# A change to a kernel

A Trainium2 kernel in raw Bass. Each change is traced through the code before it is run; then its result is given, and at the end why.

## The inputs

From the reference program:

~~~python
D_MODEL = 1024
BATCH = 1
SEQ = 512
DEPTH = 2
DEC_BATCH = 8
DEC_SEQ = 8
PAST_LEN = 2048
PAGE_SIZE = 128
N_A_LAYERS = DEPTH // 2
N_B_LAYERS = DEPTH - N_A_LAYERS
GROUP_SIZE = 16
N_GROUPS = D_MODEL // GROUP_SIZE
STATE_DIM = 64
HEAD_DIM = 64
N_Q_HEADS = D_MODEL // HEAD_DIM
N_KV_HEADS = max(1, N_Q_HEADS // 8)
Q_PER_KV = N_Q_HEADS // N_KV_HEADS
WINDOW = 128
WIN_BUF = min(WINDOW, PAST_LEN)
ATTN_SCALE = 1.0 / math.sqrt(HEAD_DIM)
PEER_HEADS = 8
N_KEYS = 128
N_EXPERTS = N_KEYS * N_KEYS
PEER_TOPK = 16
PEER_DKEY = 256
PEER_DHALF = PEER_DKEY // 2
PEER_BLOCK = 128
EPS = 1e-5
kernel_name = 'yoco_s5_swa_sink_peer_step'
~~~

The reference program's inputs, by name, type and shape:

~~~text
x_prompt: float32 [1, 512, 1024]
x_sample: float32 [8, 8, 1024]
state_ssm_re: float32 [1, 8, 64, 64]
state_ssm_im: float32 [1, 8, 64, 64]
cache_k_win: float32 [8, 128, 2, 64]
cache_v_win: float32 [8, 128, 2, 64]
norm_mix: float32 [2, 1024]
norm_ffn: float32 [2, 1024]
norm_kv: float32 [1024]
norm_final: float32 [1024]
ssm_lam_re: float32 [1, 64, 64]
ssm_lam_im: float32 [1, 64, 64]
ssm_log_dt: float32 [1, 64]
ssm_b_re: float32 [1, 64, 64, 16]
ssm_b_im: float32 [1, 64, 64, 16]
ssm_c_re: float32 [1, 64, 16, 64]
ssm_c_im: float32 [1, 64, 16, 64]
ssm_d: float32 [1, 1024]
ssm_w_glu: float32 [1, 1024, 2048]
w_kv: float32 [1024, 256]
w_q: float32 [1, 1024, 1024]
attn_sinks: float32 [1, 16]
w_o: float32 [1, 1024, 1024]
peer_w_q: float32 [2, 1024, 2048]
peer_sub_keys: float32 [2, 8, 2, 128, 128]
peer_u: float32 [2, 16384, 1024]
peer_v: float32 [2, 16384, 1024]
~~~

## The kernel

This version passes the check below. Parts that the changes do not touch are left out, as marked.

~~~python
from contextlib import ExitStack
import concourse.bass as bass
from concourse import mybir
ALU = mybir.AluOpType
ACT = mybir.ActivationFunctionType
AX = mybir.AxisListType
F32 = mybir.dt.float32
BF16 = mybir.dt.bfloat16
I32 = mybir.dt.int32
U32 = mybir.dt.uint32
P = 128
D = 1024
KT = D // P
SEQ, NSEQ, STEPS = 512, 8, 8
TOK = SEQ + NSEQ * STEPS
FULL = SEQ // P
TILES = FULL + 1
LAST = TOK - SEQ
Q = 8
CH = SEQ // Q
NC = CH + NSEQ
# ... lines 22 to 24 left out
HEADS, NKEY, TOPK = 8, 128, 16
QH, KVH, HD = 16, 2, 64
QPK = QH // KVH
WIDE = P + LAST
# ... lines 29 to 35 left out
        self.eng, self.sem, self.n = eng, sem, 0
# ... lines 37 to 45 left out
        self.eng, self.sem, self.n = eng, sem, 0
# ... lines 47 to 56 left out
PAIR_ORDER = (0, 1, 2, 3, 3, 0, 1, 2)
# ... lines 58 to 60 left out
        self.layer, self.group, self.pair, self.tile, self.i = layer, group, pair, tile, i
# ... lines 62 to 70 left out
    for layer in range(2):
# ... lines 72 to 77 left out
SLOT = all_slots()
# ... lines 79 to 89 left out
GLU_STEP = {at: n for n, at in enumerate(GLU_AT)}
# ... lines 91 to 103 left out
    return slice(0, P if q in (24, 25) else 2 * P + LAST * (q // 8 % 2))
# ... lines 105 to 108 left out
        self.tensor, self.scalar, self.vector, self.bank = {}, {}, {}, {}
        self.at = 0
# ... lines 111 to 121 left out
        self.bank[name] = len(self.bank) % 2, len(self.bank) // 2
        self.at = max(self.at, earliest)
# ... lines 124 to 133 left out
    for half in range(2):
# ... lines 135 to 137 left out
    at = TOPK * slot + 1
# ... lines 139 to 149 left out
    return start + len(steps), {i: plan.put(plan.scalar, total + 2 + n, (name + "scale", tile, i))
                                for n, i in enumerate(steps)}
def attend(plan, group):
# ... lines 153 to 155 left out
    if group == 0:
# ... lines 157 to 162 left out
        kt = plan.by_scalar(("kt", 0), 1, kv + 2)
# ... lines 164 to 166 left out
    else:
# ... lines 168 to 171 left out
        kt = plan.by_scalar(("kt", 2), 1, kv + 2)
# ... lines 173 to 195 left out
    for g in range(2):
# ... lines 197 to 199 left out
        if group and g == 0:
# ... lines 201 to 206 left out
            _, scores = softmax_steps(plan, "s", FULL, range(4), peak + 2, free + 2)
# ... lines 208 to 214 left out
        for half in range(2):
# ... lines 216 to 241 left out
def build(nc, io):
    with ExitStack() as ctx:
        def sb(name, shape, dt=F32):
            return ctx.enter_context(nc.sbuf_tensor(name, shape, dt))
        def sem(name):
            return ctx.enter_context(nc.semaphore(name))
# ... lines 248 to 279 left out
        H = area(38400, TILES, D)
# ... lines 281 to 291 left out
        XNA = area(35328, 2, D)
        GAIN = area(37376, D)
        WQ = area(43520, KT, 4 * P)
        KEYS = area(47616, 2, 4, NKEY)
        XTA = area(48640, KT, 2 * P)
        QTS = area(50688, 2, 2, 2 * P + LAST)
        SC = area(51968, 2, NKEY)
        KVN = area(7680, 2 * P)
        MASK = area(7936, 2 * P)
        W = area(13824, KT, D)
        PROBS = W.rearrange("p (t a h) (i n) -> p t a h i n", t=2, a=KVH, h=2, n=P)
        WKV = area(22016, KT, 2 * P)
# ... lines 304 to 308 left out
        GCOL = area(28352, 2, KT)
# ... lines 310 to 330 left out
        rt = sb("rt", [P, TILES, 4])
        ident = sb("ident", [P, P])
# ... lines 333 to 355 left out
        ps = ctx.enter_context(nc.psum_tensor("ps", [P, 8, 512], F32))
# ... lines 357 to 365 left out
        ends_copied, glu_late_in, c_paired = sem("ends_copied"), sem("glu_late_in"), sem("c_paired")
        k_copied, k_kept, pair_cleared = sem("k_copied"), sem("k_kept"), sem("pair_cleared")
        within_ready, within_copied, y_added = sem("within_ready"), sem("within_copied"), sem("y_added")
        turned, turned_out = sem("turned"), sem("turned_out")
        skip_scaled, states_placed = sem("skip_scaled"), sem("states_placed")
        skip_made, k_in, k_ready = sem("skip_made"), [sem(f"k_in{half}") for half in range(2)], sem("k_ready")
        v_ready, v_act = sem("v_ready"), sem("v_act")
        scanned, y_ready, y_out = sem("scanned"), sem("y_ready"), sem("y_out")
# ... lines 374 to 379 stand in the diff
        wqa_in, wkv_in, buf_in, win_out = sem("wqa_in"), sem("wkv_in"), sem("buf_in"), sem("win_out")
        wo_in, mask_in, smask_in, gcol_in = sem("wo_in"), sem("mask_in"), sem("smask_in"), sem("gcol_in")
        y_ready2, y_stored = sem("y_ready2"), sem("y_stored")
        last_ms, last_root = sem("last_ms"), sem("last_root")
        ms_ready, root_ready, x_ready = sem("ms_ready"), sem("root_ready"), sem("x_ready")
        xt_ready, xt_copied, x_cur = sem("xt_ready"), sem("xt_copied"), sem("x_cur")
        turned_q, turned_q_copied = sem("turned_q"), sem("turned_q_copied")
        sc_ready, sc_copied, halved = sem("sc_ready"), sem("sc_copied"), sem("halved")
# ... lines 388 to 413 left out
        def turned_x(tile):
            return XTA if tile < 2 else XTB
# ... lines 416 to 423 left out
        def x_of(n):
            tile = n % TILES
            if tile < 2:
                return tile, XNA[:, tile, :], XTA[:, :, tile * P:(tile + 1) * P]
            at = (tile - 2) * P
            return tile, XNB[:, tile - 2, :], XTB[:, :, at:at + (LAST if tile == FULL else P)]
        def x_rows(tile):
            return XNA[:, tile, :] if tile < 2 else XNB[:, tile - 2, :]
        def columns(tile):
            at = tile % 2 * P if tile < FULL else 2 * P
            return slice(at, at + (P if tile < FULL else LAST))
# ... lines 435 to 439 left out
        def v_copy(copy, r, pairs, ri, g2):
# ... lines 441 to 446 left out
            return copy(dst, src)
        def z_copy(copy, r):
            kt, half = r // 2, r % 2
            steps = slice(4 * half, 4 * half + 4)
            src = ps[:, r % 2, 0:4 * NC].rearrange("p (s c) -> p s c", c=NC)
            copy(ZT[:, kt, 0:SEQ].rearrange("p (a i s) -> p s i a", i=Q, s=Q)[:, steps],
# ... lines 453 to 464 left out
        def _(sp):
# ... lines 466 to 472 left out
            sp.dma_start(ident[:, :], io["ident"]).then_inc(ident_in, 16)
# ... lines 474 to 494 left out
            sp.wait_ge(z_ready, 2 * KT)
            sp.dma_start(WGLU[:, 0:4, :], glu[:, 4:8, :]).then_inc(glu_late_in, 16)
            sp.dma_start(H[:, 0:FULL, :], io["x"][0:SEQ, :].rearrange("(t p) d -> p t d", p=P)).then_inc(h_in, 16)
            sp.dma_start(H[0:LAST, FULL, :], io["x"][SEQ:TOK, :]).then_inc(h_in, 16)
            sp.dma_start(iota[:, :], io["iota"]).then_inc(iota_in, 16)
            sp.dma_start(GAIN, io["gains"][2:3, :].partition_broadcast(P)).then_inc(router_gain_in, 16)
            sp.dma_start(sinks[:, :], io["sinks"]).then_inc(sinks_in, 16)
            def load_pair(n):
                layer, m = n // 8, PAIR_ORDER[n % 8]
# ... lines 504 to 508 left out
                if n % 8 != 4:
                    sp.dma_start(WQ, wq[:, :, 4 * P * m:4 * P * (m + 1)]).then_inc(wq_in, 16)
                sp.dma_start(KEYS[:, n % 2, :, :], io["keys"][layer][:, 4 * m:4 * m + 4, :]).then_inc(wq_in, 16)
# ... lines 512 to 517 left out
            sp.wait_ge(mixed, 8)
            sp.dma_start(H[LAST:P, FULL, :], H[0:LAST, FULL, :]).then_inc(twice, 16)
# ... lines 520 to 526 left out
            sp.wait_ge(x_ready, TILES)
            sp.dma_start(GAIN, io["gains"][3:4, :].partition_broadcast(P)).then_inc(router_gain_in, 16)
# ... lines 529 to 556 left out
            sp.dma_start(H[LAST:P, FULL, :], H[0:LAST, FULL, :]).then_inc(twice, 16)
            sp.dma_start(GAINF, io["gains"][5:6, :].partition_broadcast(P)).then_inc(gainf_in, 16)
            load_pair(13)
            def store(t):
                n = P if t < FULL else LAST
                sp.wait_ge(y_ready2, FINALS.index(t) + 1)
                sp.dma_start(io["y"][t * P:t * P + n, :], H[0:n, t, :]).then_inc(y_stored, 16)
# ... lines 564 to 573 left out
        def _(dve):
            c = Chain(dve, s_dve)
            def mul(out, a, b):
                return dve.tensor_tensor(out, a, b, ALU.mult)
# ... lines 578 to 616 left out
            dve.tensor_scalar(w[:, 4, :], w[:, 4, :], -1.0, PI / 2, ALU.mult, ALU.add).then_inc(angles, 1)
            c(mul(w[:, 8, :], lr, dt))
            exact_exp(mag, w[:, 8, :])
            def spread_of_x(step):
# ... lines 621 to 625 left out
                else:
# ... lines 627 to 631 left out
                    mul(r, r, t).then_inc(spread, 1)
# ... lines 633 to 661 left out
            dve.engine_nop().then_inc(bb_ready, 1)
            n = Q - 1
            tE = TMP[:, 0:PAIRS * n * GS].rearrange("p (q s j) -> p q s j", s=n, j=GS)
            for ri in range(2):
# ... lines 666 to 670 left out
                dve.tensor_tensor(out, out, tE, ALU.add if ri else ALU.subtract).then_inc(e_ready, 1)
# ... lines 672 to 676 left out
            for ri in range(2):
                out = CA[:, ri, :, 1:Q + 1, :]
                c(mul(out, powers(pw, 0, Q + 1)[:, :, 1:Q + 1], over(CRAW[:, ri], Q)))
                c(mul(tC, powers(pw, 1, Q + 1)[:, :, 1:Q + 1], over(CRAW[:, 1 - ri], Q)))
# ... lines 681 to 684 left out
                dve.engine_nop().then_inc(ca_ready, 1)
# ... lines 686 to 694 left out
            def carry(out, now, v_in, power):
# ... lines 696 to 699 left out
                for i in range(2):
                    ins = mul(products[:, i], factor[:, i], now)
                c(ins)
                c(dve.tensor_tensor(out, v_in, products[:, 0], ALU.add))
                dve.tensor_tensor(out[:, 0], out[:, 0], products[:, 1, 1], ALU.subtract)
                c(dve.tensor_tensor(out[:, 1], out[:, 1], products[:, 1, 0], ALU.add))
# ... lines 706 to 717 left out
            dve.engine_nop().then_inc(scanned, 1)
            carry(hs.rearrange("p r b q -> p r q b"), h0.rearrange("p r b q -> p r q b"), V[:, :, :, CH:NC], 1)
            dve.engine_nop().then_inc(state_ready, 2)
            def z_copies(kt):
                dve.wait_ge(z_ready, 2 * kt + 2)
                z_copy(dve.tensor_copy, 2 * kt + 1).then_inc(z_dve, 1)
            dve.wait_ge(within_copied, 2 * PR)
            for r in range(PR):
                dve.wait_ge(y_ready, r + 1)
                for g2 in range(2):
                    kept = within(r)[:, g2]
                    dve.tensor_tensor(kept, y_bank(r, g2), kept, ALU.add).then_inc(y_added, 1)
                if r:
                    z_copies(r - 1)
            z_copies(KT - 1)
            def mean_square(n):
                t, x, _ = x_of(n)
                c(dve.scalar_tensor_tensor(x, H[:, t, :], 1.0, H[:, t, :], ALU.mult, ALU.mult,
                                           accum_out=rt[:, t, 0:1]))
                dve.tensor_scalar(rt[:, t, 0:1], rt[:, t, 0:1], 1.0 / D, EPS, ALU.mult, ALU.add).then_inc(ms_ready, 1)
            def refine(n):
                t, _, _ = x_of(n)
                dve.wait_ge(root_ready, n + 1)
                rsqrt_refined(rt[:, t, 2:3], rt[:, t, 1:2], rt[:, t, 0:1], rt[:, t, 3:4])
# ... lines 742 to 750 stand in the diff
            def mix_half(n):
# ... lines 752 to 758 stand in the diff
            route = Steps(dve, s_route)
            cand, cand2 = (x.rearrange("p a b -> p (a b)") for x in (CAND, CAND2))
            def halves(j, step):
                for i in range(2):
                    sc, sc2, v, at = SC[:, i, :], SC2[:, i, :], top[:, i, :], topi[:, i, :]
                    if step == 0:
                        if i == 0:
                            dve.wait_ge(sc_copied, j + 1)
# ... lines 767 to 783 left out
            def merge(j, step):
                if step == 0:
                    dve.wait_ge(halved, j + 1)
                    route(dve.tensor_tensor(CAND, top[:, 0, :].unsqueeze(2).to_broadcast([P, TOPK, TOPK]),
                                            top[:, 1, :].unsqueeze(1).to_broadcast([P, TOPK, TOPK]), ALU.add))
# ... lines 789 to 801 left out
            def name_experts(j, step):
# ... lines 803 to 810 left out
                elif step == 2:
                    route(mul(EQ, EQ, topi[:, :, :].unsqueeze(2).to_broadcast(full)))
                elif step == 3:
                    route(dve.tensor_reduce(picked[:, :, :], EQ, AX.X, ALU.add))
                else:
                    if j > 3:
                        dve.wait_ge(products, PE_DONE[j - 3])
                    dve.scalar_tensor_tensor(eid[:, j % 4, :], picked[:, 0, :], float(NKEY), picked[:, 1, :],
                                             ALU.mult, ALU.add).then_inc(eid_ready, 1)
# ... lines 820 to 822 left out
            def dot(j, k):
# ... lines 824 to 828 left out
                else:
                    x = x_rows(SLOT[j].tile)
                dve.tensor_tensor_reduce(UROWS[:, g % RING, :], UROWS[:, g % RING, :], x, 1.0, 0.0,
                                         ALU.mult, ALU.add, hp[:, j % 2, k:k + 1]).then_inc(dots, 1)
# ... lines 833 to 839 left out
            def add_row(j, k):
# ... lines 841 to 848 left out
                dve.scalar_tensor_tensor(H[:, t, :], VROWS[:, g % RING, :], av[:, j % 2, k:k + 1], H[:, t, :],
                                         ALU.mult, ALU.add).then_inc(rows_added, 1)
# ... lines 851 to 856 left out
            def final_square(t, n):
                dve.wait_ge(flushed, BLOCKS[max(j for j in range(SLOTS) if SLOT[j].tile == t) + 1])
                c(dve.scalar_tensor_tensor(YSQ[0:n, :], H[0:n, t, :], 1.0, H[0:n, t, :], ALU.mult, ALU.mult,
                                           accum_out=rt[0:n, t, 0:1]))
                dve.tensor_scalar(rt[0:n, t, 0:1], rt[0:n, t, 0:1], 1.0 / D, EPS, ALU.mult, ALU.add).then_inc(last_ms, 1)
# ... lines 862 to 866 left out
            def attention_mean(t):
                dve.wait_ge(a_squares, t + 1)
                dve.tensor_scalar(rt[:, t, 0:1], rt[:, t, 0:1], 1.0 / D, EPS, ALU.mult, ALU.add).then_inc(a_means, 1)
            def attention_refine(t):
# ... lines 871 to 876 left out
                mul(r, r, w).then_inc(a_refined, 1)
            def mask_scores(t, i):
# ... lines 879 to 883 left out
                dve.scalar_tensor_tensor(PROBS[:, t % 2, :, h[0]:2, i, :],
                                         ps[:, bank_of(task), 0:n].rearrange("p (a h n) -> p a h n", a=2, n=P), SCALE,
                                         MASK.rearrange("p (h n) -> p h n", n=P)[:, h[0]:2, :].unsqueeze(1)
                                         .to_broadcast([P, KVH, len(h), P]), ALU.mult, ALU.add).then_inc(emptied_by(task), 1)
# ... lines 888 to 899 left out
            def add_output(t, b):
# ... lines 901 to 903 left out
                dve.tensor_tensor(rows, rows, ps[0:tokens(t), bank_of(task), :], ALU.add).then_inc(emptied_by(task), 1)
            def sample_mask(r):
# ... lines 906 to 908 left out
                dve.scalar_tensor_tensor(SB[:, 2 * r:2 * r + 2, :],
                                         ps[:, bank_of(task), 0:2 * WIDE].rearrange("p (a b) -> p a b", a=2), SCALE,
                                         SMASK[:, 2 * r:2 * r + 2, :], ALU.mult, ALU.add).then_inc(emptied_by(task), 1)
# ... lines 912 to 947 left out
            def between(j, k):
# ... lines 949 to 963 left out
                if j > 0 and k in SLOT[j - 1].dve_rows:
# ... lines 965 to 969 left out
                if j in NORM_IN:
                    n = NORM_IN[j]
                    if k == 2:
                        if n % TILES == FULL:
                            dve.wait_ge(twice, 16 * (n // TILES + 1))
                        if n < TILES:
                            dve.wait_ge(mixed, 2 * n)
# ... lines 977 to 993 left out
            def first_slot(k):
                if k == 7:
                    mix_whole(1)
# ... lines 997 to 1014 left out
            def slots():
# ... lines 1016 to 1020 left out
                for k in SLOT[-1].dve_rows:
                    add_row(SLOTS - 1, k)
                flush(SLOTS - 1)
            def route_first(j):
                for step in range(5):
                    halves(j, step)
                for step in range(5):
                    merge(j, step)
                for step in range(5):
                    name_experts(j, step)
                invert(j)
                for step in range(5):
# ... lines 1033 to 1040 stand in the diff
            normalise(0)
            route_first(0)
            dve.wait_ge(sinks_in, 16)
            slots()
            final_square(3, P)
            final_scale(3, P)
        @block.scalar
        def _(act):
# ... lines 1049 to 1059 left out
            for s in range(Q):
                act.activation(XN[0:NC, :, Q - 1 - s, :], X[0:NC, s, :].rearrange("p (g j) -> p g j", j=GS), ACT.Copy,
                               scale=st[0:NC, 3, s:s + 1]).then_inc(normed, 1)
            act.wait_ge(bb_ready, 1)
            for ri in range(2):
                act.copy(E[:, ri, :, 0:GS], Bb[:, ri]).then_inc(ends_copied, 1)
            def turned_copy(r, out, src):
                act.wait_ge(turned, r + 1)
                act.copy(out, src).then_inc(turned_out, 1)
# ... lines 1069 to 1072 left out
            act.copy(CA[:, 0, :, 0, :], CRAW[:, 0]).then_inc(ends_copied, 1)
            act.activation(CA[:, 1, :, 0, :], CRAW[:, 1], ACT.Copy, scale=-1.0).then_inc(ends_copied, 1)
# ... lines 1075 to 1078 left out
            for ri in range(2):
                for g2 in range(2):
                    rows = slice(SD * g2, SD * g2 + SD)
                    act.activation(CPAIR[rows, ri, :, GS * g2:GS * g2 + GS], CRAW[rows, ri], ACT.Copy,
                                   scale=-1.0 if ri else 1.0).then_inc(c_paired, 1)
            for r, pairs in enumerate(VR):
                act.wait_ge(v_ready, r + 1)
                for ri in range(2):
                    for g2 in range(2):
                        v_copy(act.copy, r, pairs, ri, g2).then_inc(v_act, 1)
            act.wait_ge(ident_in, 16)
            act.wait_ge(skip_scaled, 1)
            for j in range(GS):
                last = act.activation(SKIP[:, :, j], dsk, ACT.Copy, scale=ident[0:GS, j:j + 1])
# ... lines 1093 to 1095 left out
            act.copy(HP[:, :, :, CH:NC], h0.rearrange("p r b q -> p r q b")).then_inc(states_placed, 1)
            for half in range(2):
                act.wait_ge(k_ready, half + 1)
                act.copy(K[:, Q - 1, half * PAIRS:(half + 1) * PAIRS, :],
                         ps[:, 4 + half, :].rearrange("p (g j) -> p g j", j=GS)).then_inc(k_copied, 1)
            for r in range(PR):
                act.wait_ge(within_ready, r + 1)
                for g2 in range(2):
                    act.copy(within(r)[:, g2], y_bank(r, g2)).then_inc(within_copied, 1)
            def z_copies(kt):
                act.wait_ge(z_ready, 2 * kt + 1)
                z_copy(act.copy, 2 * kt).then_inc(z_act, 1)
# ... lines 1108 to 1114 left out
            z_copies(KT - 1)
            def sigmoid(out, source, after, count):
                act.wait_ge(gate_mm, count)
                if after:
                    act.wait_ge(mixed, after)
                act.activation(out, source, ACT.Sigmoid).then_inc(gated, 1)
            def sigmoid_whole(t):
                sigmoid(XNA[:, t, :], ps[:, 3:5, :].rearrange("p a b -> p (a b)") if t else
                        ps[:, 6:8, :].rearrange("p a b -> p (a b)"), 0, t + 1)
            def sigmoid_half(n):
                rows = slice(0, P if 2 + n // 2 < FULL else LAST)
                sigmoid(SG[rows, :], ps[rows, 6, :], n + 2, n + 3)
            def root(n):
                t, _, _ = x_of(n)
                act.wait_ge(ms_ready, n + 1)
# ... lines 1130 to 1143 stand in the diff
                if j > 1:
                    act.wait_ge(dots, TOPK * j)
                else:
                    act.wait_ge(gated, 2)
                act.copy(ps[:, 3:5, :].rearrange("p a b -> p (a b)"), x_rows(s.tile)).then_inc(x_cur, 1)
            def sc_copy(j):
# ... lines 1150 to 1156 stand in the diff
                soft(act.activation(lowest[:, j % 2:j % 2 + 1], best_v[:, 0:1], ACT.Copy, scale=-1.0))
                soft.settle()
                if j > 1:
                    act.wait_ge(weights, j - 1)
                act.activation(exps[:, j % 2, :], best_v[:, :], ACT.Exp, bias=lowest[:, j % 2:j % 2 + 1],
                               accum_out=sums[:, j % 2, 0:1]).then_inc(exps_done, 1)
            def gelu(j):
                act.wait_ge(dots, TOPK * (j + 1))
                act.activation(ge[:, j % 2, :], hp[:, j % 2, :], ACT.Gelu).then_inc(gelus, 1)
            def diagonal(j, k):
                s = SLOT[j]
# ... lines 1168 to 1175 left out
                act.activation(DIAG[:, g % 4, :], (fold if s.packed else ident)[:, :], ACT.Copy,
                               scale=av[:, j % 2, k:k + 1]).then_inc(diags, 1)
            def late_copies(tile):
# ... lines 1179 to 1181 left out
                source = ps[:, 5, 0:4 * n].rearrange("p (q h n) -> p q h n", q=2, h=2)
                act.copy(QTS[:, 0, :, columns(tile)], source[:, 0])
                act.copy(QTS[:, 1, :, columns(tile)], source[:, 1]).then_inc(turned_q_copied, 1)
            def copy_turned(name, n, half):
# ... lines 1186 to 1188 left out
                act.copy(turned_x(tile)[:, 4 * half:4 * half + 4, columns(tile)],
                         ps[:, bank_of(task), :].rearrange("p (k n) -> p k n", n=P)[:, :, 0:tokens(tile)])\
                   .then_inc(emptied_by(task), 1)
            def copy_keys_values(t):
# ... lines 1193 to 1195 left out
                if t:
                    await_filled(act, ("kt", t - 1))
                if t == FULL:
                    act.wait_ge(win_out, 48)
                act.copy(KVN[0:n, :], ps[0:n, bank_of(task), 0:2 * P])
                act.copy(VT[0:n, t, :], ps[0:n, bank_of(task), P:2 * P]).then_inc(emptied_by(task), 1)
            def copy_keys(t):
                task = "kt", t
                await_filled(act, task)
                if t == FULL:
                    act.copy(KNT, ps[:, bank_of(task), 0:LAST]).then_inc(emptied_by(task), 1)
                    return
                act.wait_ge(padded, 1)
                for a in range(KVH):
                    rows = slice(a * HD, a * HD + HD)
                    last = act.copy(KZ[rows, a, t * P:(t + 1) * P], ps[rows, bank_of(task), 0:P])
                last.then_inc(emptied_by(task), 1)
            def copy_queries(group, i):
# ... lines 1214 to 1216 left out
                act.copy(QT[:, i, 0:n], ps[:, bank_of(task), 0:n]).then_inc(emptied_by(task), 1)
            def copy_probs(t, i):
# ... lines 1219 to 1222 left out
                act.copy(PROBS[:, t % 2, :, h[0]:2, i, :],
                         ps[:, bank_of(task), 0:n].rearrange("p (a h n) -> p a h n", a=2, n=P)).then_inc(emptied_by(task), 1)
            def copy_weighed(t, r):
                task = "pv", t, r
                await_filled(act, task)
                for a in range(KVH):
                    rows = slice(a * HD, a * HD + HD)
# ... lines 1230 to 1260 left out
            def square(t):
                act.wait_ge(flushed, BLOCKS[max(j for j in range(PER_LAYER) if SLOT[j].tile == t) + 1])
                act.activation(x_rows(t), H[:, t, :], ACT.Square, accum_out=rt[:, t, 0:1]).then_inc(a_squares, 1)
            def attention_root(t):
                act.wait_ge(a_means, t + 1)
                act.activation(rt[:, t, 1:2], rt[:, t, 0:1], ACT.Sqrt).then_inc(a_roots, 1)
            def shrink(t):
                act.wait_ge(a_refined, t + 1)
                act.activation(x_rows(t), H[:, t, :], ACT.Copy, scale=rt[:, t, 2:3]).then_inc(a_x, 1)
            def scale_kv_weights(k):
                act.wait_ge(wkv_in, 16)
                act.wait_ge(gcol_in, 32)
                act.activation(WKV[:, k, :], WKV[:, k, :], ACT.Copy, scale=GCOL[:, 0, k:k + 1]).then_inc(wkv_scaled, 1)
            def scale_query_weights(group, k):
                act.wait_ge(wqa_in, 16 * (group + 1))
                act.wait_ge(gcol_in, 32)
                act.activation(W[:, k, :], W[:, k, :], ACT.Copy, scale=GCOL[:, 1, k:k + 1]).then_inc(wqa_scaled, 1)
# ... lines 1278 to 1305 left out
            def scale_sample_probs(r):
                act.wait_ge(s_inverses, 1)
                for b in (2 * r, 2 * r + 1):
                    act.activation(SB[:, b, :], SB[:, b, :], ACT.Copy, scale=mx[:, 2, 2, b:b + 1]).then_inc(s_probs, 1)
            def attend(name, *at):
# ... lines 1311 to 1342 left out
                elif name == "scale":
# ... lines 1344 to 1348 left out
            def beside(j, k):
                if k == (11 if j == 1 else 9) and j in TURNED_IN:
                    q = TURNED_IN[j]
                    turned_copy_of(q, 0, query_columns(q), turned_before(q, 1))
                if k == 2 and j in COPIED_IN:
                    q = COPIED_IN[j]
                    turned_copy_of(q, 1, query_columns(q), turned_before(q, 2))
# ... lines 1356 to 1369 left out
                if k == 10 and j == 0:
                    root(1)
                    xt_copy(1)
                    for half in range(2):
                        turned_copy_of(0, half, columns(1), half + 5)
                if k == 0 and j == 1:
                    for half in range(2):
                        turned_copy_of(1, half, columns(1), half + 7)
                for step in PLAN.scalar.get((j, k), ()):
                    attend(*step)
            def final_root(t, n):
                act.wait_ge(last_ms, FINALS.index(t) + 1)
                act.activation(rt[0:n, t, 1:2], rt[0:n, t, 0:1], ACT.Sqrt).then_inc(last_root, 1)
            def slots():
                for j in range(SLOTS):
                    if j > 1 and SLOT[j].first:
                        to_psum(j)
                    if j:
                        gelu(j - 1)
                    for k in range(TOPK):
                        if j:
                            diagonal(j - 1, k)
                        beside(j, k)
                gelu(SLOTS - 1)
# ... lines 1394 to 1405 stand in the diff
            to_psum(1)
            act.wait_ge(fold_in, 16)
            slots()
            final_root(3, P)
        @block.tensor
        def _(pe):
            pe.wait_ge(ident_in, 16)
            pe.wait_ge(normed, Q)
            for r, groups in enumerate(UR):
                if r >= 4:
                    pe.wait_ge(turned_out, r - 3)
                for i, g in enumerate(groups):
                    mm = pe.transpose(ps[:, r % 4, i * NC:(i + 1) * NC], XN[0:NC, g, :, :].rearrange("p s j -> p (s j)"), ident[0:NC, 0:NC])
                mm.then_inc(turned, 1)
            pe.wait_ge(ends_copied, 2)
            for r, (ri, q0) in enumerate(WR):
# ... lines 1422 to 1424 left out
                for i in range(4):
                    mm = pe.transpose(ps[:, n % 4, i * P:(i + 1) * P], E[:, ri, q0 + i, :], ident[:, :])
# ... lines 1427 to 1441 left out
            for b in range(2):
# ... lines 1443 to 1449 left out
                pe.matmul(ps[:, 4 + b, :], ident[0:GS, :], SKIP[:, 32 * b:32 * b + 32, :].rearrange("p g j -> p (g j)"),
# ... lines 1451 to 1457 left out
            def turn_z(kt):
                pe.wait_ge(y_out, 2 * kt + 2)
                for r in (2 * kt, 2 * kt + 1):
                    if r > 1:
                        pe.wait_ge(z_dve if r % 2 else z_act, r // 2)
                    for i in range(4):
                        mm = pe.transpose(ps[:, r % 2, i * NC:(i + 1) * NC],
                                          Z[0:NC, 4 * (r % 2) + i, kt * P:(kt + 1) * P], ident[0:NC, 0:NC])
# ... lines 1466 to 1480 left out
            for r in range(PR):
# ... lines 1482 to 1485 left out
                for i in range(8):
                    q, g2 = 4 * r + i // 2, i % 2
                    rows = slice(SD * g2, SD * g2 + SD)
# ... lines 1489 to 1496 left out
            turn_z(KT - 1)
            pe.wait_ge(z_act, KT)
            pe.wait_ge(z_dve, KT)
            pe.wait_ge(glu_in, 16)
            def gate_part(t, bank, b, at, kt):
                n = P if t < FULL else LAST
                return pe.matmul(ps[0:n, bank, :], ZT[:, kt, t * P:t * P + n],
                                 WGLU[:, (kt + 4) % KT, at + 512 * b:at + 512 * (b + 1)], start=(kt == 0), stop=(kt == KT - 1))
            def gate_bank(t, bank, b, at):
                for kt in range(KT):
                    mm = gate_part(t, bank, b, at, kt)
                return mm
            def xt(n, parts):
                _, x, _ = x_of(n)
                if 0 in parts:
                    pe.wait_ge(x_ready, n + 1)
                    if n:
                        pe.wait_ge(xt_copied, n)
                for k in parts:
# ... lines 1516 to 1529 stand in the diff
                if k == 0:
                    await_both(pe, "xt", TILES + tile)
                    pe.wait_ge(turned_q_copied, 56 if tile == 3 else 57)
                n = tokens(tile)
                at = columns(tile)
                for m in (2 * k, 2 * k + 1):
                    part, kt = divmod(m, KT)
                    mm = pe.matmul(ps[:, 5, part * n:(part + 1) * n], WQ[:, kt, part * P:(part + 1) * P],
                                   XTB[:, kt, at], start=(kt == 0), stop=(kt == KT - 1))
                if k == TOPK - 1:
                    mm.then_inc(turned_q, 1)
            def scores(j):
                s = SLOT[j]
                pe.wait_ge(turned_q_copied, turned_by(j))
                if j:
                    pe.wait_ge(sc_copied, j)
                at = columns(s.tile)
                for n, q in enumerate(s.heads):
                    rows = slice(n * LAST, n * LAST + LAST) if s.packed else slice(0, P)
                    for i in range(2):
                        mm = pe.matmul(ps[rows, 2, i * P:(i + 1) * P], QTS[:, q % 2, i, at],
                                       KEYS[:, q // 2 % 2, q % 2 * 2 + i, :], start=True, stop=True)
                mm.then_inc(sc_ready, 1)
            def add_product(j, k):
                s = SLOT[j]
# ... lines 1555 to 1574 left out
            def turn(name, n, half, piece):
                task = (name, n, half)
                bank = begin(task, piece)
                if piece == 0:
                    if name == "ax":
                        pe.wait_ge(a_x, n + 1)
                    else:
                        pe.wait_ge(x_ready, n + 1)
                        pe.wait_ge(mixed, 8)
                for i in (2 * piece, 2 * piece + 1):
                    k = 4 * half + i
                    mm = pe.transpose(ps[:, bank, i * P:(i + 1) * P], x_rows(n % TILES)[:, k * P:(k + 1) * P], ident[:, :])
                end(mm, task, piece == 1)
            def keys_values(t, piece):
                task = "kv", t
                bank = begin(task, piece)
                if piece == 0:
                    await_both(pe, "ax", t)
                    pe.wait_ge(wkv_scaled, KT)
                for k in (2 * piece, 2 * piece + 1):
                    mm = pe.matmul(ps[0:tokens(t), bank, 0:2 * P], turned_x(t)[:, k, columns(t)], WKV[:, k, :],
                                   start=(k == 0), stop=(k == KT - 1))
                end(mm, task, piece == 3)
            def turn_keys(t):
                task = "kt", t
                bank = begin(task, 0)
                await_emptied(pe, ("kv", t))
                end(pe.transpose(ps[:, bank, 0:P], KVN[:, 0:P], ident[:, :]), task, True)
            def attention_queries(group, i, piece):
                task = "q", group, i
                bank = begin(task, piece)
                if piece == 0:
                    await_both(pe, "ax", FULL if group else 1)
                    pe.wait_ge(wqa_scaled, KT * (group + 1))
# ... lines 1609 to 1613 left out
            def attention_scores(t, i):
# ... lines 1615 to 1617 left out
                await_emptied(pe, ("kt", t))
# ... lines 1619 to 1664 left out
            def sample_scores(r):
# ... lines 1666 to 1669 left out
                await_emptied(pe, ("kt", FULL))
# ... lines 1671 to 1695 left out
            def attend(name, *at):
                if name in ("xt", "ax"):
# ... lines 1698 to 1700 left out
                elif name == "kt":
# ... lines 1702 to 1720 left out
            def beside(j, k):
                if k == 0 and j == 1:
                    for half in range(2):
                        queries(1, half, columns(1), 6 + half, range(KT))
                    scores(2)
                places = FIRST_QUERY_AT if j == 1 else QUERY_AT
                if j in TURNED_IN and k in places:
                    q = TURNED_IN[j]
                    if k == places[0]:
                        if q < 8:
                            pe.wait_ge(xt_copied, 2)
                        else:
                            await_both(pe, "xt", {1: FULL, 2: TILES + 1, 3: TILES + (2 if q < 26 else FULL)}[q // 8])
                    half, first = divmod(2 * places.index(k), KT)
                    queries(q, half, query_columns(q), turned_before(q, half), range(first, first + 2))
                if j in LATE_IN:
                    late_queries(LATE_IN[j], k)
                if k == 4 and 0 < j < SLOTS - 2:
                    scores(j + 2)
                if (j, k) in GLU_STEP:
                    n, kt = divmod(GLU_STEP[j, k], KT)
                    n, value = divmod(n, 2)
                    if kt == 0:
                        pe.wait_ge(mixed if value else gated, n + 2)
                    mm = gate_part(2 + n // 2, 7 if value else 6, n % 2, 0 if value else D, kt)
                    if kt == KT - 1:
                        mm.then_inc(value_ready if value else gate_mm, 1)
# ... lines 1748 to 1755 left out
                for k in range(TOPK):
                    add_product(SLOTS - 1, k)
            banks = [(6 + b, b, D) for b in range(2)] + [(b, b, 0) for b in range(2)]
            for bank, b, at in banks:
                for kt in range(4):
                    gate_part(0, bank, b, at, kt)
            pe.wait_ge(glu_late_in, 16)
# ... lines 1763 to 1778 stand in the diff
                mm = gate_bank(1, b, b, 0)
            mm.then_inc(value_ready, 1)
            pe.wait_ge(gated, 2)
            xt(1, range(KT))
            pe.wait_ge(xt_copied, 2)
            for half in range(2):
                queries(0, half, columns(1), half + 4, range(KT))
            slots()
        @block.gpsimd
        def _(pool):
            pool.wait_ge(gain_in, 16)
            pool.wait_ge(b_in, 16)
            for g2 in range(2):
                rows = slice(SD * g2, SD * g2 + SD)
# ... lines 1793 to 1802 left out
            for half in range(2):
                pool.wait_ge(k_ready, half + 1)
                groups = slice(half * PAIRS, (half + 1) * PAIRS)
# ... lines 1806 to 1808 left out
            def gather_u(j, k):
# ... lines 1810 to 1814 left out
                pool.indirect_dma_start(UROWS[:, g % RING, :], None, io[f"peer_u{SLOT[j].layer}"],
                                        bass.IndirectOffsetOnAxis(ap=eid[:, j % 4, k:k + 1], axis=0))\
                    .then_inc(u_in[g % RING], 16)
            def gather_v(j, k):
                g = TOPK * j + k
                if g >= RING:
                    before, row = divmod(g - RING, TOPK)
                    if row in SLOT[before].rows:
                        pool.wait_ge(products, PE_DONE[before] + SLOT[before].rows.index(row) + 1)
                    else:
                        pool.wait_ge(rows_added, DVE_DONE[before] + SLOT[before].dve_rows.index(row) + 1)
                pool.indirect_dma_start(VROWS[:, g % RING, :], None, io[f"peer_v{SLOT[j].layer}"],
# ... lines 1827 to 1835 left out
def _laid_out(inp):
# ... lines 1837 to 1841 left out
    x = np.concatenate([f["x_prompt"].reshape(SEQ, D), f["x_sample"].reshape(TOK - SEQ, D)])
    lam = [f["ssm_lam_re"][0], f["ssm_lam_im"][0], np.broadcast_to(f["ssm_log_dt"][0][:, None], (G, SD))]
    row, col = np.arange(P)[:, None], np.arange(2 * P)[None, :]
    seen = (row + P - col >= 0) & (row + P - col < P)
    masks = np.concatenate([np.where(seen & (col >= P), 0.0, NEG), np.where(seen, 0.0, NEG)], 1).astype(np.float32)
    step, b, col = (row % STEPS)[:, :, None], np.arange(NSEQ)[None, :, None], np.arange(WIDE)[None, None, :]
    new = col - P
    seen = np.where(new < 0, step + P - col < P, (new // STEPS == b) & (new % STEPS <= step))
# ... lines 1850 to 1901 left out
~~~

## The check

Each version is built for the chip and then run in the instruction-level simulator with its race detector on. The run must end, and the outputs must be finite and agree with the reference within bounds. A version can fail by a data race, a semaphore race, a deadlock, NaN or inf, wrong values, a read of memory that it has not written, or a refusal by the build. The simulator fills memory that was never written with NaN and refuses most reads of bytes that still belong to an earlier tile.

## Change 1, to the kernel above

~~~diff
--- before.py
+++ after.py
@@ -374,6 +374,7 @@
         z_ready, z_act, z_dve = sem("z_ready"), sem("z_act"), sem("z_dve")
         glu_in, h_in, gate_mm = sem("glu_in"), sem("h_in"), sem("gate_mm")
         gated, value_ready, mixed = sem("gated"), sem("value_ready"), sem("mixed")
+        first_value, raw_ready, raw_turned = sem("first_value"), sem("raw_ready"), sem("raw_turned")
         states_out, state_ready = sem("states_out"), sem("state_ready")
         s_dve, s_act = sem("s_dve"), sem("s_act")
         wq_in, iota_in, sinks_in, gainf_in = sem("wq_in"), sem("iota_in"), sem("sinks_in"), sem("gainf_in")
@@ -742,9 +743,16 @@
             def normalise(n):
                 t, x, _ = x_of(n)
                 dve.scalar_tensor_tensor(x, H[:, t, :], rt[:, t, 2:3], GAIN, ALU.mult, ALU.mult).then_inc(x_ready, 1)
+            def mix_first(b):
+                at = slice(512 * b, 512 * b + 512)
+                dve.wait_ge(gated, 1)
+                dve.wait_ge(first_value, b + 1)
+                c(mul(XNA[:, 0, at], XNA[:, 0, at], ps[:, b, :]))
+                c(dve.tensor_tensor(H[:, 0, at], H[:, 0, at], XNA[:, 0, at], ALU.add))
+                mul(XNA[:, 1, at], H[:, 0, at], GAIN[:, at]).then_inc(raw_ready, 1)
             def mix_whole(t):
                 dve.wait_ge(gated, t + 1)
-                dve.wait_ge(value_ready, t + 1)
+                dve.wait_ge(value_ready, t)
                 c(mul(XNA[:, t, :], XNA[:, t, :], ps[:, 0:2, :].rearrange("p a b -> p (a b)")))
                 dve.tensor_tensor(H[:, t, :], H[:, t, :], XNA[:, t, :], ALU.add).then_inc(mixed, 1)
                 dve.wait_ge(mixed, t + 1)
@@ -752,7 +760,7 @@
                 t, at = 2 + n // 2, n % 2 * 512
                 rows = slice(0, P if t < FULL else LAST)
                 dve.wait_ge(gated, n + 3)
-                dve.wait_ge(value_ready, n + 3)
+                dve.wait_ge(value_ready, n + 2)
                 c(mul(SG[rows, :], SG[rows, :], ps[rows, 7, :]))
                 dve.tensor_tensor(H[rows, t, at:at + 512], H[rows, t, at:at + 512], SG[rows, :], ALU.add).then_inc(mixed, 1)
                 dve.wait_ge(mixed, n + 3)
@@ -1033,8 +1041,10 @@
                     halves(j + 1, step)
             dve.wait_ge(y_ready, PR)
             dve.wait_ge(h_in, 32)
-            mix_whole(0)
             dve.wait_ge(router_gain_in, 16)
+            for b in range(2):
+                mix_first(b)
+            dve.engine_nop().then_inc(mixed, 1)
             dve.wait_ge(iota_in, 16)
             mean_square(0)
             refine(0)
@@ -1130,14 +1140,18 @@
                 act.activation(rt[:, t, 1:2], rt[:, t, 0:1], ACT.Sqrt).then_inc(root_ready, 1)
             def xt_copy(n):
                 _, _, xt = x_of(n)
-                act.wait_ge(xt_ready, n + 1)
+                act.wait_ge(xt_ready, n)
                 source = ps[:, 6:8, :].rearrange("p a (k n) -> p (a k) n", n=P)[:, :, 0:xt.shape[2]]
                 act.copy(xt, source).then_inc(xt_copied, 1)
-            def turned_copy_of(q, half, at, count):
+            def raw_copy(b):
+                act.wait_ge(raw_turned, b + 1)
+                source = ps[:, 6 + b, :].rearrange("p (k n) -> p k n", n=P)
+                return act.copy(XTA[:, 4 * b:4 * b + 4, 0:P], source)
+            def turned_copy_of(q, half, at, count, bank=5):
                 act.wait_ge(turned_q, count)
                 if half == 0 and q > 1:
                     act.wait_ge(sc_ready, LAST_USE[q - 2] + 1)
-                act.copy(QTS[:, q % 2, half, at], ps[:, 5, at]).then_inc(turned_q_copied, 1)
+                act.copy(QTS[:, q % 2, half, at], ps[:, bank, at]).then_inc(turned_q_copied, 1)
             def to_psum(j):
                 s = SLOT[j]
                 act.wait_ge(x_ready, TILES * s.layer + s.tile + 1)
@@ -1150,7 +1164,12 @@
                 act.wait_ge(sc_ready, j + 1)
                 if j > 0:
                     act.wait_ge(halved, j)
-                act.copy(SC.rearrange("p a n -> p (a n)"), ps[:, 2, 0:2 * P]).then_inc(sc_copied, 1)
+                if SLOT[j].layer == 0 and SLOT[j].tile == 0:
+                    act.wait_ge(x_ready, 1)
+                    act.activation(SC.rearrange("p a n -> p (a n)"), ps[:, 2, 0:2 * P], ACT.Copy,
+                                   scale=rt[:, 0, 2:3]).then_inc(sc_copied, 1)
+                else:
+                    act.copy(SC.rearrange("p a n -> p (a n)"), ps[:, 2, 0:2 * P]).then_inc(sc_copied, 1)
             soft = Steps(act, s_soft)
             def softmax(j):
                 act.wait_ge(ranked, j + 1)
@@ -1394,12 +1413,13 @@
                 for k in range(TOPK):
                     diagonal(SLOTS - 1, k)
             sigmoid_whole(0)
+            raw_copy(0)
+            raw_copy(1).then_inc(xt_copied, 1)
             root(0)
-            xt_copy(0)
             act.wait_ge(states_out, 32)
             for q in range(2):
                 for half in range(2):
-                    turned_copy_of(q, half, columns(0), 2 * q + half + 1)
+                    turned_copy_of(q, half, columns(0), 2 * q + half + 1, 4 if (q, half) == (0, 1) else 5)
                 sc_copy(q)
             softmax(0)
             sigmoid_whole(1)
@@ -1516,14 +1536,20 @@
                     mm = pe.transpose(ps[:, 6 + k // 4, (k % 4) * P:(k % 4 + 1) * P], x[:, k * P:(k + 1) * P], ident[:, :])
                 if KT - 1 in parts:
                     mm.then_inc(xt_ready, 1)
-            def queries(q, half, at, copied, parts):
+            def raw_turn(b):
+                pe.wait_ge(raw_ready, b + 1)
+                for k in range(4):
+                    mm = pe.transpose(ps[:, 6 + b, k * P:(k + 1) * P],
+                                      XNA[:, 1, (4 * b + k) * P:(4 * b + k + 1) * P], ident[:, :])
+                mm.then_inc(raw_turned, 1)
+            def queries(q, half, at, copied, parts, bank=5):
                 x = (XTB if q // 8 % 2 else XTA)[:, :, at]
                 if 0 in parts:
                     pe.wait_ge(wq_in, wq_by(q // 2))
                     pe.wait_ge(turned_q_copied, copied)
                 col = q % 2 * 2 * P + half * P
                 for k in parts:
-                    mm = pe.matmul(ps[:, 5, at], WQ[:, k, col:col + P], x[:, k, :], start=(k == 0), stop=(k == KT - 1))
+                    mm = pe.matmul(ps[:, bank, at], WQ[:, k, col:col + P], x[:, k, :], start=(k == 0), stop=(k == KT - 1))
                 if KT - 1 in parts:
                     mm.then_inc(turned_q, 1)
             def late_queries(tile, k):
@@ -1763,16 +1789,25 @@
             for bank, b, at in banks:
                 for kt in range(4, KT):
                     mm = gate_part(0, bank, b, at, kt)
-                if b:
-                    mm.then_inc(value_ready if at == 0 else gate_mm, 1)
-            gate_bank(1, 3, 0, D)
+                if at == 0:
+                    mm.then_inc(first_value, 1)
+                elif b:
+                    mm.then_inc(gate_mm, 1)
             pe.wait_ge(gated, 1)
-            xt(0, range(KT))
+            raw_turn(0)
+            for kt in range(2):
+                gate_part(1, 3, 0, D, kt)
+            raw_turn(1)
+            gate_part(1, 3, 0, D, 2)
             pe.wait_ge(xt_copied, 1)
-            for q in range(2):
-                for half in range(2):
-                    queries(q, half, columns(0), 2 * q + half, range(KT))
-                scores(q)
+            queries(0, 0, columns(0), 0, range(KT))
+            queries(0, 1, columns(0), 0, range(KT), 4)
+            scores(0)
+            for half in range(2):
+                queries(1, half, columns(0), 2 + half, range(KT))
+            scores(1)
+            for kt in range(3, KT):
+                gate_part(1, 3, 0, D, kt)
             gate_bank(1, 4, 1, D).then_inc(gate_mm, 1)
             pe.wait_ge(mixed, 1)
             for b in range(2):
~~~

### Trace

1. The diff in order.
 - Three semaphores are added: `first_value`, `raw_ready`, `raw_turned`.
 - DVE gets `mix_first(b)` (banks 0 and 1, XNA[:,0], H[:,0], XNA[:,1]). `mix_whole` and `mix_half` wait for one less `value_ready`.
 - The DVE prologue replaces `mix_whole(0)` by two `mix_first` calls and an `engine_nop` that raises `mixed`.
 - ACT: `xt_copy` waits for `xt_ready` n. `raw_copy` (banks 6 and 7 to XTA) is new, `turned_copy_of` takes a bank, and `sc_copy` scales by rt[:,0,2:3] for tile 0 of layer 0.
 - The ACT prologue swaps `xt_copy(0)` for the raw copies and reads bank 4 for (0,1).
 - PE: `raw_turn` is new and `queries` takes a bank. The prologue splits the bank 3 gate group around the turns and queries.

2. Value counts. The `banks` list is (6,0,D), (7,1,D), (0,0,0), (1,1,0). In the second loop bank 7 raises `gate_mm` to 1, bank 0 raises `first_value` to 1 and bank 1 raises it to 2. `value_ready` loses its tile 0 increment. `gate_bank(1,1,1,0)` now makes it 1, and `mix_whole(1)` waits `value_ready, t` = 1. The first half tile makes it 2, and `mix_half(0)` waits n + 2 = 2. The last, n = 5, waits 7 = 1 + 6. `mixed` stays 1 (nop) + 1 + 6 = 8, which `sp.wait_ge(mixed, 8)` needs. The counts agree.

3. DVE data flow for b = 0. It waits for `gated` 1 and `first_value` 1, multiplies XNA[:,0,0:512] by bank 0 under `c`, adds into H under `c`, then writes H*GAIN to XNA[:,1,0:512]. GAIN is covered by the `router_gain_in` wait, now placed before, and H by `h_in` 32. While DVE reads bank 0, PE may be writing bank 1, which is another bank. For b = 1, bank 1 is complete at `first_value` 2. May the nop raise `mixed` too early? Its consumer, `pe.wait_ge(mixed, 1)`, protects banks 0 and 1, and both reads of them were settled by `c` before the nop. Only the last XNA[:,1] product may be unfinished when the nop is issued, and that has its own `raw_ready`. `mean_square(0)` reads H and overwrites XNA[:,0], both settled.

4. Does XNA[:,1] collide? `raw_turn(0)` reads columns 0 to 511 after `raw_ready` 1 while DVE may write 512 to 1023, so the bytes are disjoint. The next writer is ACT's `sigmoid_whole(1)`, after `raw_copy(1)`, which waits for `raw_turned` 2; PE has read both halves by then. DVE's later in-place product waits for `gated` 2. Another tenant of words 36352 to 37375 is conceivable, since the full layout is left out. ZT and WGLU cannot live there: `sigmoid_whole(1)` already overwrites this row before gates of tiles 2 to 4 use them. `states_out` used to precede the first write of this row, and the placement of the state buffer is in omitted lines, so nothing printed shows a conflict.

5. Banks 6 and 7. PE's gates for tile 0 fill them, ACT's sigmoid reads them, and `pe.wait_ge(gated, 1)` precedes `raw_turn(0)`. Block k of half b goes to bank 6+b, columns k*128, and `raw_copy` puts it in XTA[:,4b+k,0:128], the right index. ACT reads bank 6 while PE turns into 7: separate banks. `raw_copy(0)` carries no increment. Does `xt_copied` 1 cover it? It comes from the following ACT copy. The Trainium skill's tensor-engine page describes the ACT queue as strict FIFO; `late_copies` also signals two copies through its second, so the printed code relies on the same in-order completion. PE's `xt(1)` also waits for `xt_copied` 1 before reusing 6 and 7.

6. `xt_ready` counts: `xt(0)` is gone, so `xt(1)` makes it 1, and `xt_copy(1)` waits 1 and makes `xt_copied` 2. That matches `pe.wait_ge(xt_copied, 2)`.

7. Bank 4. `queries(0,1)` waits for a copied count of 0 and writes bank 4 columns 0:128, while ACT may read bank 5 for (0,0). The counts on `turned_q` are 1 then 2; ACT waits 1 then 2, reading 5 then 4. `queries(1,0)` waits `turned_q_copied` 2, so bank 5 is free and bank 4 has also been read. `queries(1,1)` waits 3, and ACT's matching counts are 3 and 4. `gate_bank(1,4,1,D)` comes later on PE, behind the wait for 2, so its start overwrites a bank already read. The last earlier users of bank 4 were y work. DVE's z copies and `y_added` precede `raw_ready` in its own stream, and PE waited for `z_dve` KT.

8. Bank 3 group: kt = 0, 1, 2 and later 3 to 7, with start only at kt = 0 and stop at 7. Between them PE writes 7, 5, 4, 2 and 5. The Trainium skill's PSUM page confines a `first_mm` clear to its own bank and written quadrants. No intervening write is in bank 3, so the partial sum survives. `gate_mm` 2 follows after bank 4.

9. Deadlock on `x_ready` 1 in `sc_copy(0)`? DVE needs `root_ready` 1 in `refine(0)`. ACT issues `root(0)` after the raw copies, which need `raw_turned` 2, from `raw_ready` 2, from `first_value` 2; all of these are issued before PE's `xt_copied` wait. `root` then needs `ms_ready` 1, which needs only DVE work and the `iota_in` load. `normalise(0)` raises `x_ready` before `route_first(0)` waits for scores. There is no cycle.

10. Arithmetic. The old row was H*r*GAIN; the raw row is H*GAIN. Projection and key product are linear, and scores have tokens on partitions, so scale=rt[:,0,2:3] applies r per token. Later queries of layer 0 for q = 2 to 7 cover tiles 0 and 1 together from XTA, and the condition scales every tile 0 slot and only those, matching raw columns 0:128. Tile 0 is not packed. Layer 1 refills XTA through `copy_turned` and takes the plain copy.

11. Does rt[:,0,2:3] last? `square(0)` waits for `flushed` past the last tile 0 slot, and attention refinement comes afterwards. The first read waits for `x_ready` 1, behind refinement. `dot` still gets normalised XNA[:,0] from `normalise(0)`. Rounding moves slightly, which could matter only at a near tie in the top 16.

12. Forecast: no printed line leaves an access unordered or a count short. The riskiest new access is the borrowed XNA[:,1]. `raw_ready` closes its reads and `raw_turned` 2 before `sigmoid_whole(1)` closes its reuse. What remains is the unprinted layout and near ties in ranking. A pass is expected.

Verdict before the run: it passes the check (chance of passing: 86 in 100).

### Result

The version passed the check. It also gave the right result on a Trainium2 chip.

## Why change 1 passed

A near version deadlocked:

~~~text
DeadlockException: Deadlock detected!
simulate(): machine quiescent with 14 timeline(s) still parked — deadlock:
  Core 0: ACT is stuck at I-8906 (TensorCopy, kernel.py:1145): xt_ready (Sem188) is 1 and must be >= 2. Everything found on this core that adds to it has run; PE I-13339 (Matmult, kernel.py:1536) is the last in program order.
  Core 0: PL is stuck at I-19780 (RegisterMove, just before kernel.py:1861): products (Sem206) is 0 and must be >= 1. PE I-13364 (Matmult, kernel.py:1589) would add 1, but comes 20 ins
~~~

From that version to this one:

~~~diff
--- before.py
+++ after.py
@@ -1141,5 +1141,5 @@
             def xt_copy(n):
                 _, _, xt = x_of(n)
-                act.wait_ge(xt_ready, n + 1)
+                act.wait_ge(xt_ready, n)
                 source = ps[:, 6:8, :].rearrange("p a (k n) -> p (a k) n", n=P)[:, :, 0:xt.shape[2]]
                 act.copy(xt, source).then_inc(xt_copied, 1)
~~~

The easiest thing to break was the count on `xt_ready`. Tile 0 used to go through `xt(0)` and `xt_copy(0)`. Its turn now uses `raw_turn`, which raises `raw_turned`. The prologue's `xt(1, range(KT))` is therefore the first to raise `xt_ready`, to 1. `xt_copy(1)` meets exactly that through `act.wait_ge(xt_ready, n)`.

The near version kept `n + 1`. Its message shows ACT at `xt_copy`, with `xt_ready` at 1 where 2 is needed and every increment found for it already run. Likely the Pool wait on `products` is a consequence: PE needs `pe.wait_ge(xt_copied, 2)` before its slots, and only that ACT copy gives the 2.

`xt_copied` keeps its old numbering, because `raw_copy(1).then_inc(xt_copied, 1)` replaces tile 0's increment. The same shift is made for `value_ready` in `mix_whole` (`t`) and `mix_half` (`n + 2`). Values stay right because `sc_copy` multiplies tile 0's raw scores by `rt[:, 0, 2:3]`, after `x_ready` 1.

The deciding rule comes from the code and the message: once an increment is removed, each wait must ask for no more than the remaining ones supply.

The trace in hindsight. Step 6 decided it: `xt(1)` makes `xt_ready` 1 and `xt_copy(1)` waits for 1, the very count the near version missed. Steps 2, 7 and 9 recount correctly.

One list is short. Step 8's "Between them PE writes 7, 5, 4, 2 and 5" omits the last two items; the order is 7, 5, 4, 2, 5, 5, 2, and bank 3 is still absent.

Step 4 left the state buffer's placement open, and step 10 took "Tile 0 is not packed" and the later query columns from lines that are left out in whole or in part. The pass in the simulator shows no conflict or wrong value there, and the chip run gave the right result. It also settles step 11's near-tie doubt for the tested inputs only.

To carry over. When one call of a counted producer moves to a new semaphore, recount every wait on the old one, and check that the replacement still supplies the consumer's separate completion count.
